# A change to a kernel

A Trainium2 kernel in Tile. Each change is traced through the code before it is run; then its result is given, and at the end why.

## The inputs

From the reference program:

~~~python
D_MODEL = 2048
BATCH = 1
SEQ = 256
DEPTH = 1
N_META = 16
CHUNK = 128
N_BRANCH = 4
BRANCH_W = D_MODEL // 4
EPS = 1e-6
LRU_BLOCKS = 8
LRU_BLOCK_DIM = BRANCH_W // LRU_BLOCKS
LRU_CONV = 4
LRU_PAD = (2, 1)
LRU_C = 8.0
HY_CONV = 3
HY_PAD = (1, 1)
HY_BANDS = 16
HY_EMB = 1 + 2 * HY_BANDS
HY_FFN = 64
HY_SIN_FREQ = 1.0
HY_DECAY_MIN = 3.07
HY_DECAY_MAX = 15.35
HY_FILTER_SCALE = 0.004
RET_HEADS = 4
RET_DK = BRANCH_W // RET_HEADS
RET_DV = BRANCH_W // RET_HEADS
ROPE_BASE = 10000.0
HG_HEADS = 4
HG_EXPAND = BRANCH_W // HG_HEADS
D_FF = -(-8 * D_MODEL // (3 * 256)) * 256
GATE_COLS = N_BRANCH * D_MODEL
MIX_COLS = 14 * BRANCH_W
N_IN_COLS = MIX_COLS + GATE_COLS
F32 = jnp.float32
kernel_name = "hybrid_rglru_hyena_retention_hgrn2_encoder"
~~~

The reference program's inputs, by name, type and shape:

~~~text
x: float32 [1, 256, 2048]
meta: float32 [16, 2048]
norm_mix: float32 [1, 2048]
norm_ffn: float32 [1, 2048]
w_in: float32 [1, 2048, 15360]
lru_conv_w: float32 [1, 4, 512]
lru_conv_b: float32 [1, 512]
lru_wa: float32 [1, 2, 8, 64, 64]
lru_ba: float32 [1, 2, 512]
lru_wx: float32 [1, 2, 8, 64, 64]
lru_bx: float32 [1, 2, 512]
lru_lambda: float32 [1, 2, 512]
hy_conv_w: float32 [1, 3, 1536]
hy_conv_b: float32 [1, 1536]
hy_w1: float32 [1, 33, 64]
hy_b1: float32 [1, 64]
hy_w2: float32 [1, 64, 64]
hy_b2: float32 [1, 64]
hy_w3: float32 [1, 64, 1024]
hy_decay: float32 [1, 1024]
hy_bias: float32 [1, 512]
hgrn_lb_logits: float32 [1, 512]
w_branch_out: float32 [1, 4, 512, 2048]
w_out: float32 [1, 2048, 2048]
ffn_w_gate: float32 [1, 2048, 5632]
ffn_w_up: float32 [1, 2048, 5632]
ffn_w_down: float32 [1, 5632, 2048]
norm_final: float32 [2048]
~~~

## The kernel

This version passes the check below. Parts that the changes do not touch are left out, as marked.

~~~python
import math
from contextlib import ExitStack
import numpy as np
import concourse.bass as bass
import concourse.tile as tile
from concourse import mybir
from concourse.masks import make_identity
F32 = mybir.dt.float32
F32R = mybir.dt.float32r
U8 = mybir.dt.uint8
AF = mybir.ActivationFunctionType
ALU = mybir.AluOpType
PSUM = bass.MemoryType.PSUM
P = 128
D = 2048
SEQ = 256
META = 16
T = SEQ + META
LEAD = 48
W = 512
NW = 4
KT = D // P
EPS = 1e-6
NFREQ = 512
MIX = 14 * W
LEVELS = (64, 32, 16, 8, 4, 2, 1)
GU_HALF = (6, 5)
NS, NH, NT = 7, 6, 8
NPOOL = 2
NWARM = 40
WPAD = 64
WAHEAD = 250
MAGIC = 12582912.0
TWO_PI_1 = 6.28125
TWO_PI_2 = float(np.float32(2 * math.pi - TWO_PI_1))
BORDER = (1, 3, 2, 0)
C_AX, C_AG, C_BU, C_CQ, C_CK, C_CV, C_CG, C_DQ, C_DFF, C_DFB, C_DI, C_DG = 0, 1, 2, 5, 6, 7, 8, 9, 10, 11, 12, 13
def mix_chunks():
    pairs = lambda *cs: [((c, w), (c, w + 1)) for c in cs for w in (0, 2)]
    heads = lambda hp: [((c, 2 * hp), (c, 2 * hp + 1)) for c in (C_DFF, C_DFB, C_DQ, C_DI, C_DG)]
    return {"A": pairs(C_AX, C_AG), "B": [((C_BU + 1, w), (C_BU + 2, w)) for w in range(NW)] + pairs(C_BU),
            "C": pairs(C_CQ, C_CK, C_CV, C_CG), "D": heads(0), "E": heads(1)}
SCHED = "BBBBBCDDDDCBCDECEECCGEECCAGAAGAG"
PCOL = {}
_n = 0
for _name, _w in (("norm_mix", 16), ("ind", P), ("norm_ffn", 16), ("lcw", 16), ("lcb", 4), ("lba", 8), ("lbx", 8), ("lam", 8),
                  ("hcw", 36), ("hcb", 12), ("hbias", 4), ("lb", 4), ("b1", 1), ("b2", 1), ("dec", 8),
                  ("negt", 2), ("nyq", 1), ("fill", 48)):
    PCOL[_name] = _n
    _n += _w
NPAR = _n
def body(tc, a, out):
    nc = tc.nc
    V, G, A, PE = nc.vector, nc.gpsimd, nc.scalar, nc.tensor
    MUL, ADD, SUB = ALU.mult, ALU.add, ALU.subtract
    st = ExitStack()
    pool = lambda name, bufs=1, **k: st.enter_context(tc.tile_pool(name=name, bufs=bufs, **k))
# ... lines 58 to 63 left out
    def ps(name="ps", shape=(P, 512)):
        return psp.tile(list(shape), F32, tag="ps", name=name)
    par = const.tile([P, NPAR], F32, name="par")
    nc.sync.dma_start(par[:, :PCOL["norm_ffn"]], a["par"][:, :PCOL["norm_ffn"]])
    def pc(name, i=0, rows=P):
        return par[:rows, PCOL[name] + i:PCOL[name] + i + 1]
    ident = const.tile([P, P], F32, name="ident")
    make_identity(nc, ident)
    last = {}
    behind = {}
    def after(ins, prev):
        tc.add_manual_dep(ins.ins, prev.ins.name, mybir.DependencyInfo(
            mybir.DependencyClass.NoSync, mybir.DependencyReason.DATA), reason="order at the head")
    wpos = [0]
    first = []
    def piece(kt, cols, dst=None, skip=0):
        i = wpos[0]
        wpos[0] += 1
        with tc.high_priority(offset=WAHEAD if i >= 6 else 0):
            raw = rawp.tile([P, kt, cols], F32, tag="raw", name="raw")
            nc.sync.dma_start(raw, a["w"][i].rearrange("p (k n) -> p k n", k=kt))
            if dst:
                hi, lo = dst
            else:
                hi, lo = [p.tile([P, 1024 + WPAD], F32R, tag=x, name=x)[:, skip:skip + 1024]
                          .rearrange("p (k n) -> p k n", k=kt) for p, x in ((hip, "hi"), (lop, "lo"))]
            if i < NPOOL:
                for j in range(kt):
                    ins = G.tensor_scalar(hi[:, j], raw[:, j], 1.0, 0.0, op0=MUL, op1=ADD)
                    if "G" in last:
                        after(ins, last["G"])
                    ins = G.tensor_tensor(lo[:, j], raw[:, j], hi[:, j].bitcast(F32), op=SUB)
                    last["G"] = ins
            else:
                ins = A.copy(hi, raw)
                if i in behind:
                    after(ins, behind[i][0])
                ins = V.tensor_tensor(lo, raw, hi.bitcast(F32), op=SUB)
                if i in behind:
                    after(ins, behind[i][1])
            if i == 1:
                first.append(ins.ins)
        return hi, lo
    later = []
    def xs_gemm(xh, xl, kts, at=2):
        acc = [accp.tile([P, 512], F32, tag="acc", name=f"acc{t}") for t in range(2)]
# ... lines 110 to 124 left out
    def lut(*args, new=False, **kw):
        ins = A.activation(*args, **kw)
        if new or not group:
            group.append([])
            del group[:-2]
        group[-1].append(ins.ins)
        if len(group) > 1:
            for prev in group[-2]:
                tc.add_manual_dep(ins.ins, prev.name, mybir.DependencyInfo(
                    mybir.DependencyClass.NoSync, mybir.DependencyReason.DATA), reason="table order")
        return ins
    def split(hi, lo, src):
        A.copy(hi, src)
        V.tensor_sub(lo, src, hi.bitcast(F32))
    def rsqrt(dst, ssum, scale):
        V.tensor_scalar(dst, ssum, scale, EPS, op0=MUL, op1=ADD)
        A.activation(dst, dst, AF.Sqrt)
        V.reciprocal(dst, dst)
    np_ = pool("n")
    nh, nl = [np_.tile([P, KT, LEAD + T], F32R, tag=x, name=x)[:, :, LEAD:] for x in ("nh", "nl")]
    gp = pool("g", 12)
    def half(name):
        return gp.tile([P, 512], F32, tag="half", name=name)
    ph1 = ExitStack()
    zp = ph1.enter_context(tc.tile_pool(name="z", bufs=1))
    mx = ExitStack()
    poolm = lambda name, bufs=1, **k: mx.enter_context(tc.tile_pool(name=name, bufs=bufs, **k))
    mc = poolm("mc")
    mp = poolm("mp")
    def S(name, *dims, rows=P, dt=F32):
        return mp.tile([rows, *dims], dt, tag="S", name=name, bufs=NS)
    def H(name, *dims, rows=P, dt=F32):
        if math.prod(dims) <= 512:
            return gp.tile([rows, *dims], dt, tag="half", name=name)
        return mp.tile([rows, *dims], dt, tag="H", name=name, bufs=NH)
    def TT(name, *dims, rows=P, dt=F32):
        return mp.tile([rows, *dims], dt, tag="T", name=name, bufs=NT)
    def tiny(name, *dims, rows=P, dt=F32):
        return mp.tile([rows, *dims], dt, tag="tiny", name=name, bufs=8)
    mlp = H("mlp", 128 + T, rows=64)
    f2 = mc.tile([P, T], F32, name="f2")
    def sine(dst, src, bias):
        x = TT("sx", T, rows=64)
        k = TT("sk", T, rows=64)
        V.tensor_scalar(x, src, bias, None, op0=ADD)
        V.tensor_scalar(k, x, 1.0 / (2 * math.pi), MAGIC, op0=MUL, op1=ADD)
        V.tensor_scalar(k, k, -MAGIC, None, op0=ADD)
        for c in (TWO_PI_1, TWO_PI_2):
            V.scalar_tensor_tensor(x, k, -c, x, op0=MUL, op1=ADD)
        V.tensor_scalar(x, x, 3.1415925, -3.1415925, op0=ALU.min, op1=ALU.max)
        A.activation(dst, x, AF.Sin)
    def sines():
        G.dma_start(mlp, a["mlp"])
        p1 = ps("pf1")
        PE.matmul(p1[:64, :T], mlp[:33, 0:64], mlp[:33, 128:], start=True, stop=True)
        f1 = TT("f1", T, rows=64)
        sine(f1, p1[:64, :T], pc("b1", rows=64))
        p2 = ps("pf2")
        PE.matmul(p2[:64, :T], mlp[:, 64:128], f1, start=True, stop=True)
        sine(f2[:64], p2[:64, :T], pc("b2", rows=64))
        G.memset(f2[64:], 0.0)
    warm = tiny("warm", 1)
    V.memset(warm, 1.0)
    A.activation(warm, warm, AF.Sqrt)
    xm = TT("xm", 256)
    nc.sync.dma_start(xm, a["meta"].rearrange("t (p c) -> (t p) c", p=8))
    xts = []
    for t in range(2):
        halves = [zp.tile([P, 1024], F32, tag=f"z{2 * t + i}", name=f"x{t}_{i}") for i in range(2)]
        for i in range(2):
            nc.sync.dma_start(halves[i], a["x"][t * P:t * P + P, i * 1024:i * 1024 + 1024])
        xts.append(halves)
    nc.sync.dma_start(par[:, PCOL["norm_ffn"]:], a["par"][:, PCOL["norm_ffn"]:])
    ss = tiny("ss", 3, 4)
    rs = tiny("rs", 3)
    def quarter(g, q):
        return xts[g][q // 2][:, q % 2 * 512:q % 2 * 512 + 512]
    dump = H("dump", 256)
    A.activation(dump, xm, AF.Square, accum_out=ss[:, 2, 0:1])
# ... lines 204 to 232 left out
    def rescale(q):
        for t in range(2):
            x, r = quarter(t, q), rs[:, t:t + 1]
            if t == 0:
                ins = A.activation(x, x, AF.Copy, scale=r)
            else:
                ins = V.tensor_scalar(x, x, r, None, op0=MUL)
            after(ins, last["AV"[t]])
            last["AV"[t]] = ins
# ... lines 242 to 256 left out
    def late(eng, ins):
        tc.add_manual_dep(ins.ins, anchor[eng].ins.name, mybir.DependencyInfo(
            mybir.DependencyClass.NoSync, mybir.DependencyReason.DATA), reason="after the norm")
    zl = [zp.tile([P, NW, SEQ], F32R, tag=f"z{b}", name=f"zl{b}") for b in range(4)]
    zh = [zp.tile([P, NW, SEQ], F32R, tag=f"z{4 + b}", name=f"zh{b}") for b in range(4)]
    lbw = mc.tile([P, 2, NW], F32, name="lbw")
    sp = mc.tile([P, 2, 8], F32, name="sp")
    adec = mc.tile([P, 8], F32, name="adec")
    masks = mc.tile([P, len(LEVELS), P], U8, name="masks")
    lower = mc.tile([P, 4, P], F32, name="lower")
    late(1, V.memset(lower, 1.0))
    V.memset(lower[:, :, 0:1], 0.0)
    def mix_chunk(t0):
        acc = [accp.tile([P, T], F32, tag="acc", name=f"mix{c}") for c in range(2)]
        for q in range(4):
            wh, wl = piece(4, 256, skip=16 if t0 else 0)
            for j in range(4):
                k = 4 * q + j
                for c in range(2):
                    s = slice(c * P, c * P + P)
                    o = acc[c][:, t0:T]
                    PE.matmul(o, wh[:, j, s], nh[:, k, t0:T], start=(k == 0), stop=False)
                    PE.matmul(o, wh[:, j, s], nl[:, k, t0:T], start=False, stop=False)
                    PE.matmul(o, wl[:, j, s], nh[:, k, t0:T], start=False, stop=(k == KT - 1))
        return acc
    def put_z(b, w, n, z):
        split(zh[b][:, w:w + n], zl[b][:, w:w + n], z)
    def conv3(dst, src, ct, t0):
        n = T - t0
        w = lambda k: pc("hcw", 3 * ct + k)
        A.activation(dst, src[:, t0:T], AF.Identity, scale=w(1), bias=pc("hcb", ct))
        d0 = 0 if t0 else 1
        V.scalar_tensor_tensor(dst[:, d0:], src[:, t0 + d0 - 1:T - 1], w(0), dst[:, d0:], op0=MUL, op1=ADD)
        V.scalar_tensor_tensor(dst[:, :n - 1], src[:, t0 + 1:T], w(2), dst[:, :n - 1], op0=MUL, op1=ADD)
    spec = [mc.tile([P, 2, W], F32, name=f"spec{f}") for f in range(2)]
    wrap = mc.tile([P, NW, 31], F32, name="wrap")
    fwd = [x.rearrange("p (t a) b -> p t (a b)", t=2) for x in (zh[2], zl[2])]
    def mm3(o, w, x, start, stop):
        for i, (a_, b_) in enumerate(((0, 0), (0, 1), (1, 0))):
            PE.matmul(o, w[a_], x[b_], start=start and i == 0, stop=stop and i == 2)
    def filters():
        sines()
        late(0, A.activation(adec, par[:, PCOL["dec"]:PCOL["dec"] + 8], AF.Abs))
        w3 = S("w3", 1024)
        G.dma_start(w3, a["hy_w3"])
        dec = S("dec", 1024)
        G.dma_start(dec, a["hy_decay"].partition_broadcast(P))
        A.activation(dec, dec, AF.Abs)
        fwd_t = S("fwd_t", 2, NFREQ)
        G.dma_start(fwd_t, a["dft"])
        split(fwd[0], fwd[1], fwd_t)
        hs = [H(f"hs{t}", W) for t in range(2)]
        hd = [H(f"hd{t}", W) for t in range(2)]
        hb = [H(f"hb{t}", W) for t in range(2)]
        for t in range(2):
            e = S("fe", 1024)
            A.activation(e, dec, AF.Exp, scale=pc("negt", t))
            for hf in range(2):
                pf = ps("pf3")
                PE.matmul(pf, f2[:, t * P:t * P + P], w3[:, hf * 512:hf * 512 + 512], start=True, stop=True)
                dst = e[:, 0:512] if hf == 0 else hb[t]
                V.tensor_tensor(dst, pf, e[:, hf * 512:hf * 512 + 512], op=MUL)
            if t == 0:
                V.memset(hb[0][0:1, :], 0.0)
            V.tensor_tensor(hs[t], e[:, 0:512], hb[t], op=ADD)
            V.tensor_tensor(hd[t], e[:, 0:512], hb[t], op=SUB)
        for s in range(4):
            pk = ps("pk")
            if s % 2 == 0:
                src = []
                for x in hs if s == 0 else hd:
                    src.append((H("hh", W, dt=F32R), H("hl", W, dt=F32R)))
                    split(*src[-1], x)
            for t in range(2):
                mm3(pk, [f[:, t, s * P:s * P + P] for f in fwd], src[t], t == 0, t == 1)
                if s == 2 and t == 0:
                    for j in range(2):
                        PE.matmul(pk[0:1, :], pc("nyq"), hb[j], start=False, stop=False)
            A.copy(spec[s % 2][:, s // 2], pk)
        tail = tiny("trow", 31)
        G.dma_start(tail, a["trow"].partition_broadcast(P))
        pw = ps("pw")
        for c in range(8):
            PE.matmul(pw[:, c * 31:c * 31 + 31], w3[:, c * P:c * P + P], f2[:, T - 31:T], start=True, stop=True)
        ew = TT("ew", 8, 31)
        V.tensor_tensor(ew, adec[:, :, None].to_broadcast([P, 8, 31]), tail[:, None, :].to_broadcast([P, 8, 31]), op=MUL)
        A.activation(ew, ew, AF.Exp, scale=-1.0)
        V.tensor_tensor(ew, ew, pw[:, 0:248].rearrange("p (c l) -> p c l", c=8), op=MUL)
        V.memset(wrap, 0.0)
        V.tensor_copy(wrap[:, :, 15:31], ew[:, 0:4, 15:31])
        V.tensor_tensor(wrap[:, :, 16:31], wrap[:, :, 16:31], ew[:, 4:8, 14::-1], op=SUB)
    def mixer_b():
        u = S("u", NW, T)
        for w in range(NW):
            if w == 3:
                with tc.issue_after(first[0]):
                    filters()
            acc = yield 0
            x1 = TT("x1", T)
            conv3(x1, acc[0], NW + w, 0)
            vv = TT("vv", T)
            conv3(vv, acc[1], 2 * NW + w, 0)
            V.tensor_tensor(u[:, w], x1, vv, op=MUL)
        x0 = S("x0", NW, SEQ)
        for wp in range(2):
            acc = yield META - 2
            for c in range(2):
                conv3(x0[:, 2 * wp + c], acc[c], 2 * wp + c, META)
        inv_t = S("inv_t", 4, SEQ)
        G.dma_start(inv_t, a["idft"])
        inv = zh[0], zl[0]
        split(*inv, inv_t)
        fwd_m = H("fwd_m", NFREQ)
        G.dma_start(fwd_m, a["dftm"])
        fwdm = H("fwdm", NFREQ, dt=F32R)
        A.copy(fwdm, fwd_m)
        V.tensor_sub(fwdm[64:96], fwd_m[64:96], fwdm[64:96].bitcast(F32))
# ... lines 374 to 377 left out
        for t in range(3):
            pu = ps("pu")
            for w in range(NW):
                src = u[:, w, META + t * P:META + t * P + P] if t < 2 else um[:, w]
                PE.transpose(pu[:, w * P:w * P + P], src, ident)
            if t < 2:
                split(ut[0][:, t], ut[1][:, t], pu)
            else:
                A.copy(utm, pu)
                V.tensor_sub(utm[32:64], pu[32:64], utm[32:64].bitcast(F32))
        ys = []
        for f in range(2):
            pr = []
            for s in (f, f + 2):
                pu = ps("pd")
                for t in range(2):
                    mm3(pu, [f[:, t, s * P:s * P + P] for f in fwd], [x[:, t] for x in ut], t == 0, False)
                PE.matmul(pu, fwdm[:, s * P:s * P + P], utm, start=False, stop=True)
                pr.append(pu)
            y = [H(f"y{f}{i}", W) for i in range(2)]
            yp = [S(f"y{f}{x}", 2, W, dt=F32R) for x in "hl"]
# ... lines 399 to 407 left out
            if f == 0:
                G.tensor_copy(y[0][0:1], rr[0:1])
                G.tensor_copy(y[1][0:1], ii[0:1])
            for i in range(2):
                split(yp[0][:, i], yp[1][:, i], y[i])
            ys.append(yp)
        prod = S("prod", NW, META, META)
        win = bass.AP(tensor=wrap.tensor, offset=wrap.offset, ap=[list(wrap.ap[0]), [31, NW], [1, META], [1, META]])
        V.tensor_tensor(prod, win, u[:, :, META - 1::-1][:, :, None, :].to_broadcast([P, NW, META, META]), op=MUL)
        ycor = tiny("ycor", NW, META)
        V.tensor_reduce(ycor, prod, op=ADD, axis=mybir.AxisListType.X)
        for wp in range(2):
            z = H("zb", 2, SEQ)
            py = ps("py")
            for c in range(2):
                w = 2 * wp + c
                for s in range(4):
                    mm3(py[:, c * SEQ:c * SEQ + SEQ], [y[:, s // 2, w * P:w * P + P] for y in ys[s % 2]],
                        [x[:, s] for x in inv], s == 0, s == 3)
            for c in range(2):
                w = 2 * wp + c
                V.scalar_tensor_tensor(z[:, c], u[:, w, META:], pc("hbias", w), py[:, c * SEQ:c * SEQ + SEQ],
                                       op0=MUL, op1=ADD)
            wsl = slice(2 * wp, 2 * wp + 2)
            V.tensor_tensor(z[:, :, SEQ - META:], z[:, :, SEQ - META:], ycor[:, wsl], op=ADD)
            V.tensor_tensor(z, z, x0[:, wsl], op=MUL)
            put_z(1, 2 * wp, 2, z)
        yield
    def head_out(b, pos, gate, group, h0=0):
        n = len(pos)
        on = [H(f"on{i}", 4, P) for i in range(n)]
        rs = tiny("rsh", 4 * n)
        if group:
            mv = tiny("mv", 4 * n, 2)
            for i in range(4 * n):
                bs = tiny("bs", 6)
                V.bn_stats(bs, pos[i // 4][:, i % 4 * P:i % 4 * P + P])
                V.bn_aggr(mv[:, i], bs)
            rsqrt(rs, mv[:, :, 1], 1.0)
        else:
            ss = tiny("ssh", 4 * n)
            for i in range(4 * n):
                A.activation(on[i // 4][:, i % 4], pos[i // 4][:, i % 4 * P:i % 4 * P + P], AF.Square,
                             accum_out=ss[:, i:i + 1])
            rsqrt(rs, ss, 1.0 / P)
        for m in range(n):
            for j in range(4):
                i = 4 * m + j
                src = pos[m][:, j * P:j * P + P]
                if group:
                    V.tensor_scalar(on[m][:, j], src, mv[:, i, 0:1], rs[:, i:i + 1], op0=SUB, op1=MUL)
                else:
                    V.tensor_scalar(on[m][:, j], src, rs[:, i:i + 1], None, op0=MUL)
            pt = ps("pt")
            for j in range(4):
                PE.transpose(pt[:, j * P:j * P + P], on[m][:, j], ident)
            z = H("zz", 2, SEQ)
            V.tensor_tensor(z, pt.rearrange("p (h t) -> p h t", h=2), gate[:, 2 * m:2 * m + 2], op=MUL)
            put_z(b, h0 + 2 * m, 2, z)
    def silu(dst, src):
        n = dst.shape[-1]
        sg = TT("sg", n)
        A.activation(sg, src, AF.Sigmoid)
        V.tensor_tensor(dst, src, sg, op=MUL)
    ready = []
    def mixer_d(hp):
        if not ready:
            ready.append(True)
            with tc.issue_after(first[0]):
                logit = par[:, PCOL["lb"]:PCOL["lb"] + NW]
                late(1, V.tensor_tensor(lbw[:, 0], logit, logit, op=SUB))
                A.activation(lbw[:, 0], lbw[:, 0], AF.Exp)
                V.reciprocal(lbw[:, 1], lbw[:, 0])
# ... lines 481 to 487 left out
        acc = yield 0
# ... lines 489 to 492 left out
        fb = H("fb", 2, SEQ)
        acc = yield META
        for c in range(2):
            h = 2 * hp + c
            A.activation(fb[:, c], acc[c][:, META:], AF.Sigmoid)
            V.tensor_scalar(fb[:, c], fb[:, c], lbw[:, 1, h:h + 1], lbw[:, 0, h:h + 1], op0=MUL, op1=ADD)
        q = H("q", 2, SEQ)
        acc = yield META
        for c in range(2):
            silu(q[:, c], acc[c][:, META:])
        vi = H("vi", 2, T)
        acc = yield 0
        for c in range(2):
            A.copy(vi[:, c], acc[c])
        gt = H("gt", 2, SEQ)
        acc = yield META
        for c in range(2):
            silu(gt[:, c], acc[c][:, META:])
        bs = H("bs", 4, P)
        A.activation(bs.rearrange("p (h c) t -> p h (c t)", h=2), ff[:, :, META:], AF.Ln)
        bm = tiny("bm", 2, META)
        A.activation(bm, ff[:, :, 0:META], AF.Ln)
# ... lines 515 to 528 left out
        kb = H("kb", 2, SEQ)
        V.tensor_scalar(kb, fb, -1.0, 1.0, op0=MUL, op1=ADD)
        kfs = kf[:, :, META:]
        vt = H("vt", 2, 2 * P)
        vtm = H("vtm", 2 * P)
        pv = ps("pv")
        for c in range(2):
# ... lines 536 to 548 left out
        for i in range(4):
            s = slice(i * P, i * P + P)
            PE.matmul(psd[:, s], ksf[:, s], qf[:, s], start=True, stop=True)
        A.copy(sc.rearrange("p c n -> p (c n)"), psd)
        for li, m in enumerate(LEVELS):
            nb = 512 // (2 * m)
            ex = S("ex", 2, 512)
            blk = lambda t: t.rearrange("p (n t) -> p n t", t=2 * m)
# ... lines 557 to 572 left out
            for i in range(4):
                s = slice(i * P, i * P + P)
                PE.matmul(pl[:, s], qk[:, 1, s], qk[:, 0, s], start=True, stop=True)
            V.copy_predicated(sc, masks[:, li][:, None, :].to_broadcast([P, 4, P]),
                              pl.rearrange("p (c n) -> p c n", c=4))
        hc = lambda t, c: t.rearrange("p (h c) t -> p h c t", h=2)[:, :, c]
        cx = [TT(f"cx{i}", 2, P) for i in range(5)]
        V.tensor_tensor(ptot, ptot, hc(pe, 0)[:, :, P - 1:P], op=ADD)
        V.tensor_tensor(cx[0], ptot.to_broadcast([P, 2, P]), hc(pe, 0), op=SUB)
# ... lines 582 to 597 left out
        V.tensor_tensor(km[:, 1], km[:, 0], btot.to_broadcast([P, 2, META]), op=ADD)
        A.activation(km, km, AF.Exp)
        V.tensor_tensor(km, km, kf[:, :, 0:META][:, None].to_broadcast([P, 2, 2, META]), op=MUL)
        sx = H("sx_", 4, P)
        px = ps("px")
        pm = ps("pm")
        for c in range(2):
            PE.matmul(px[:, (2 * c) * P:(2 * c + 1) * P], cx[4][:, c], cx[0][:, c], start=True, stop=True)
            PE.matmul(px[:, (2 * c + 1) * P:(2 * c + 2) * P], cx[3][:, c], cx[2][:, c], start=True, stop=True)
            PE.matmul(pm[:, (2 * c) * P:(2 * c + 1) * P], kmp[:, 0, c], cx[1][:, c], start=True, stop=True)
            PE.matmul(pm[:, (2 * c + 1) * P:(2 * c + 2) * P], kmp[:, 1, c], cx[2][:, c], start=True, stop=True)
        A.copy(sx.rearrange("p c n -> p (c n)"), px)
        sm = H("sm", 4, P)
        A.copy(sm.rearrange("p c n -> p (c n)"), pm)
        po = ps("po")
        for c in range(2):
            for t in range(2):
                i = 2 * c + t
                o = po[:, i * P:i * P + P]
                PE.matmul(o, sc[:, i], vt[:, t, c * P:c * P + P], start=True, stop=False)
                PE.matmul(o, sx[:, i], vt[:, 1 - t, c * P:c * P + P], start=False, stop=False)
                PE.matmul(o, sm[:, i], vtm[:, c * P:c * P + P], start=False, stop=True)
        head_out(3, [po], gt, False, 2 * hp)
        yield
    def mixer_c():
        rope = H("rope", 2, T)
        with tc.issue_after(first[0]):
            G.dma_start(rope, a["rope"])
        def rotate(x, n):
            y = S("rot", NW, n)
            G.dma_start(y[0:64], x[64:128])
            G.dma_start(y[64:128], x[0:64])
            cs = rope[:, 0, T - n:][:, None, :].to_broadcast([P, NW, n])
            sn = rope[:, 1, T - n:][:, None, :].to_broadcast([P, NW, n])
            V.tensor_tensor(x, x, cs, op=MUL)
            V.tensor_tensor(y, y, sn, op=MUL)
            V.tensor_tensor(x, x, y, op=ADD)
        cq = S("cq", NW, SEQ)
        for hp in range(2):
            acc = yield META
            for c in range(2):
                A.copy(cq[:, 2 * hp + c], acc[c][:, META:])
        rotate(cq, SEQ)
        ck = S("ck", NW, T)
        for hp in range(2):
            acc = yield 0
            for c in range(2):
                A.copy(ck[:, 2 * hp + c], acc[c])
        rotate(ck, T)
        cv = S("cv", NW, T)
        for hp in range(2):
            acc = yield 0
            for c in range(2):
                A.copy(cv[:, 2 * hp + c], acc[c])
        vt = S("cvt", 2, W)
        vtm = H("cvtm", W)
        for t0, dst in ((META, vt[:, 0]), (META + P, vt[:, 1]), (0, vtm)):
            pv = ps("pv")
            for h in range(NW):
                PE.transpose(pv[:, h * P:h * P + P], cv[:, h, t0:t0 + P], ident)
            A.copy(dst, pv)
        cg = S("cg", NW, SEQ)
        for hp in range(2):
            acc = yield META
            for c in range(2):
                silu(cg[:, 2 * hp + c], acc[c][:, META:])
        pos = []
        for hp in range(2):
            po = ps("poc")
            for c in range(2):
                h = 2 * hp + c
                dm = H("dm", 2, SEQ)
                G.dma_start(dm, a["decay"][:, h])
                dmm = TT("dmm", SEQ)
                G.dma_start(dmm, a["decaym"][:, h])
                pc_ = ps("psc")
                for t in range(2):
                    PE.matmul(pc_[:, t * SEQ:t * SEQ + SEQ], ck[:, h, META + t * P:META + t * P + P], cq[:, h],
                              start=True, stop=True)
                pcm = ps("pscm")
                PE.matmul(pcm[:, 0:SEQ], ck[:, h, 0:P], cq[:, h], start=True, stop=True)
                V.tensor_tensor(dm, pc_.rearrange("p (t n) -> p t n", t=2), dm, op=MUL)
                V.tensor_tensor(dmm, pcm[:, 0:SEQ], dmm, op=MUL)
                for t in range(2):
                    o = po[:, (2 * c + t) * P:(2 * c + t + 1) * P]
                    i = slice(t * P, t * P + P)
                    v_ = slice(h * P, h * P + P)
                    PE.matmul(o, dm[:, 0, i], vt[:, 0, v_], start=True, stop=False)
                    PE.matmul(o, dm[:, 1, i], vt[:, 1, v_], start=False, stop=False)
                    PE.matmul(o, dmm[:, i], vtm[:, v_], start=False, stop=True)
            pos.append(po)
        head_out(2, pos, cg, True)
        yield
    def mixer_a():
        with tc.issue_after(first[0]):
            lam = par[:, PCOL["lam"]:PCOL["lam"] + 8]
            s1, s2, s3 = tiny("s1", 8), tiny("s2", 8), tiny("s3", 8)
            late(0, A.activation(s1, lam, AF.Abs))
            A.activation(s1, s1, AF.Exp, scale=-1.0)
            V.tensor_scalar(s2, s1, 2.0, None, op0=ADD)
# ... lines 698 to 704 left out
            V.tensor_tensor(s3, s3, s1, op=MUL)
            late(1, V.tensor_scalar(s2, lam, -1.0, 0.0, op0=MUL, op1=ALU.max))
            V.scalar_tensor_tensor(s3, s3, 2.0, s2, op0=MUL, op1=ADD)
            V.tensor_scalar(sp[:, 0], s3, 8.0, None, op0=MUL)
# ... lines 709 to 712 left out
        xc = S("xc", NW, T)
        for wp in range(2):
            acc = yield 0
            for c in range(2):
                w = 2 * wp + c
                tap_ = lambda k: pc("lcw", 4 * w + k)
                o = xc[:, w]
                A.activation(o, acc[c], AF.Identity, scale=tap_(2), bias=pc("lcb", w))
                V.scalar_tensor_tensor(o[:, 2:], acc[c][:, :T - 2], tap_(0), o[:, 2:], op0=MUL, op1=ADD)
                V.scalar_tensor_tensor(o[:, 1:], acc[c][:, :T - 1], tap_(1), o[:, 1:], op0=MUL, op1=ADD)
                V.scalar_tensor_tensor(o[:, :T - 1], acc[c][:, 1:], tap_(3), o[:, :T - 1], op0=MUL, op1=ADD)
        rr, gg = [], []
        for d in range(2):
            t0 = META * d
            n = T - t0
            r = S(f"r{d}", NW, n)
            g = S(f"gi{d}", NW, n)
            for w in range(NW):
                for j, (dst, bias) in enumerate(((r, "lba"), (g, "lbx"))):
                    pg = ps("pg")
                    PE.matmul(pg[:, :n], lruw[d][:, 2 * w + j], xc[:, w, t0:], start=True, stop=True)
                    lut(dst[:, w], pg[:, :n], AF.Sigmoid, bias=pc(bias, NW * d + w), new=(d == w == j == 0))
            V.tensor_tensor(g, g, xc[:, :, t0:], op=MUL)
            rr.append(r)
            gg.append(g)
        aas = []
        for d in range(2):
            r, n = rr[d], T - META * d
            aa = S(f"aa{d}", NW, n)
            aas.append(aa)
            for w in range(NW):
                i = NW * d + w
                lut(aa[:, w], r[:, w], AF.Exp, scale=sp[:, 1, i:i + 1], new=(d == w == 0))
                lut(r[:, w], r[:, w], AF.Tanh, scale=sp[:, 0, i:i + 1])
            for w in range(NW):
                sq = TT("sq", n)
                V.tensor_tensor(sq, aa[:, w], aa[:, w], op=MUL)
                V.scalar_tensor_tensor(r[:, w], sq, 1.0, r[:, w], op0=ADD, op1=MUL)
        for d in range(2):
            lut(rr[d], rr[d], AF.Sqrt, new=(d == 0))
        for d in range(2):
            g, aa = gg[d], aas[d]
            V.tensor_tensor(g, g, rr[d], op=MUL)
            for w in range(NW):
                o = (slice(None), w, slice(None, None, -1 if d else 1))
                V.tensor_tensor_scan(g[o], aa[o], g[o], 0.0, op0=MUL, op1=ADD)
        hsum = gg[1]
        V.tensor_tensor(hsum, hsum, gg[0][:, :, META:], op=ADD)
        for wp in range(2):
            acc = yield META
            z = H("za", 2, SEQ)
            for c in range(2):
                lut(z[:, c], acc[c][:, META:], AF.Gelu_apprx_tanh, new=(wp == c == 0))
            V.tensor_tensor(z, z, hsum[:, 2 * wp:2 * wp + 2], op=MUL)
            put_z(0, 2 * wp, 2, z)
        yield
    sigs = {}
    nsh, nsl = nh[:, :, META:], nl[:, :, META:]
    def gate(d, b, first=False):
        acc = xs_gemm(nsh, nsl, range(KT))
        for t in range(2):
            s = half("sig")
            lut(s, acc[t], AF.Sigmoid, new=first and t == 0)
            sigs[d, b, t] = s
    mixers = {"A": mixer_a(), "B": mixer_b(), "C": mixer_c(), "D": mixer_d(0), "E": mixer_d(1)}
    wants = {}
    border = iter(BORDER)
    for m in SCHED:
        if m == "G":
            gate(0, next(border))
        else:
            if m not in wants:
                wants[m] = next(mixers[m])
            wants[m] = mixers[m].send(mix_chunk(wants[m]))
    mx.close()
    mgp = ph1.enter_context(tc.tile_pool(name="mg", bufs=3))
    mtp = ph1.enter_context(tc.tile_pool(name="mt", bufs=1))
    mth = mtp.tile([P, KT, SEQ], F32R, name="mth")
    mtl = mtp.tile([P, KT, SEQ], F32R, name="mtl")
    def up(d):
        mg = [mgp.tile([P, 512], F32, tag="mg", name="mg") for _ in range(2)]
        for i, b in enumerate(BORDER):
            acc = xs_gemm(zh[b], zl[b], range(NW))
            for t in range(2):
                s = sigs.pop((d, b, t))
                if i == 0:
                    V.tensor_tensor(mg[t], acc[t], s, op=MUL)
                else:
                    V.tensor_tensor(s, acc[t], s, op=MUL)
                    G.tensor_tensor(mg[t], mg[t], s, op=ADD)
        def turn(t):
            pt = ps("ptm")
            for j in range(4):
                PE.transpose(pt[:, j * P:j * P + P], mg[t][:, j * P:j * P + P], ident)
            o = (slice(None), slice(4 * d, 4 * d + 4), slice(t * P, t * P + P))
            split(mth[o], mtl[o], pt.rearrange("p (k n) -> p k n", k=4))
# ... lines 809 to 814 left out
    n2h = np_.tile([P, KT, SEQ], F32R, tag="nh", name="n2h")
    n2l = np_.tile([P, KT, SEQ], F32R, tag="nl", name="n2l")
    ssum = const.tile([P, 2, 2, 4], F32, name="ssum")
    rstd = const.tile([P, 2, 2], F32, name="rstd")
    hh = {}
    def sumsq(i, t, d):
        dump = half("dump")
        A.activation(dump, hh[t, d], AF.Square, accum_out=ssum[:, i, t, d:d + 1])
    def norm(i):
        V.tensor_reduce(rstd[:, i], ssum[:, i], op=ADD, axis=mybir.AxisListType.X)
        rsqrt(rstd[:, i], rstd[:, i], 1.0 / D)
    for d in range(4):
        acc = xs_gemm(mth, mtl, range(KT))
# ... lines 828 to 832 left out
        def turn(d, kp):
            pt = ps("pt2")
            for j in range(2):
                for t in range(2):
                    c = (2 * kp + j) * P
                    PE.transpose(pt[:, j * SEQ + t * P:j * SEQ + t * P + P], hh[t, d][:, c:c + P], ident)
            for j in range(2):
                k = 4 * d + 2 * kp + j
                src = pt[:, j * SEQ:j * SEQ + SEQ]
                A.activation(n2h[:, k], src, AF.Copy, scale=pc("norm_ffn", k))
                V.scalar_tensor_tensor(n2l[:, k], src, pc("norm_ffn", k), n2h[:, k].bitcast(F32), op0=MUL, op1=SUB)
# ... lines 844 to 849 left out
    hidh = [hid_p.tile([P, 4 * n, SEQ], F32R, tag=f"hid{i}h", name=f"hidh{i}") for i, n in enumerate(GU_HALF)]
    hidl = [hid_p.tile([P, 4 * n, SEQ], F32R, tag=f"hid{i}l", name=f"hidl{i}") for i, n in enumerate(GU_HALF)]
# ... lines 852 to 854 left out
        def turn(t, s):
            pt = ps("pth")
            for j in range(4):
                PE.transpose(pt[:, j * P:j * P + P], s[:, j * P:j * P + P], ident)
            o = (slice(None), slice(4 * c, 4 * c + 4), slice(t * P, t * P + P))
            split(hidh[part][o], hidl[part][o], pt.rearrange("p (k n) -> p k n", k=4))
# ... lines 861 to 865 left out
    def add(acc, t, d, last):
        V.tensor_tensor(hh[t, d], acc, hh[t, d], op=ADD)
        if last:
            sumsq(1, t, d)
            G.tensor_tensor(hh[t, d], hh[t, d], nf[:, d * 512:d * 512 + 512], op=MUL)
    def down(part, ds):
        for d in ds:
            acc = xs_gemm(hidh[part], hidl[part], range(4 * GU_HALF[part]))
            for t in range(2):
                add(acc[t], t, d, part == 1)
    def finish(t):
        r = rstd[:, 1, t:t + 1]
        V.tensor_reduce(r, ssum[:, 1, t], op=ADD, axis=mybir.AxisListType.X)
        rsqrt(r, r, 1.0 / D)
        for d in range(4):
            if d % 2:
                A.activation(hh[t, d], hh[t, d], AF.Copy, scale=r)
            else:
                V.tensor_scalar(hh[t, d], hh[t, d], r, None, op0=MUL)
            nc.sync.dma_start(out[t * P:t * P + P, d * 512:d * 512 + 512], hh[t, d])
# ... lines 886 to 891 left out
    nf = pool("nf").tile([P, D], F32, name="nf")
# ... lines 893 to 896 left out
    held = [[p.tile([P, m, 2, 512], F32R, tag=tag + x, name="held") for p, m, tag in
             ((hid_p, 6, "hid0"), (np_, n - 6, "n"))] for x in "hl"]
    held = [h[0][:, i] if i < 6 else h[1][:, i - 6] for i in range(n) for h in held]
    for i in range(n):
        piece(2, 512, dst=(held[2 * i], held[2 * i + 1]))
    for t in range(2):
        acc = accp.tile([P, 512], F32, tag="acc", name="last")
# ... lines 904 to 918 left out
    pos = n / f32(T - 1)
# ... lines 920 to 943 left out
    dec = np.zeros((T, 4, SEQ))
# ... lines 945 to 955 left out
def cols(v):
    v = np.asarray(v)
    return v.reshape(-1, P).T
def pack(inp):
# ... lines 960 to 962 left out
    ws = []
    def rows(w, kt):
        g = w.shape[0] // (P * kt)
        ws.append(w.reshape(g, kt, P, w.shape[1]).transpose(0, 2, 1, 3).reshape(g, P, kt * w.shape[1]))
    wg = w_in[:, MIX:]
    wb = inp["w_branch_out"][0]
    def w_gates(d, bs=BORDER):
        for b in bs:
            rows(wg[:, b * D + d * 512:b * D + d * 512 + 512], 2)
# ... lines 972 to 978 left out
    def w_up(d):
        for b in BORDER:
            rows(wb[b][:, d * 512:d * 512 + 512], 2)
# ... lines 982 to 987 left out
    def w_gu(c):
        rows(inp["ffn_w_gate"][0][:, c * 512:c * 512 + 512], 2)
        rows(inp["ffn_w_up"][0][:, c * 512:c * 512 + 512], 2)
    def w_down(part):
        r0 = 0 if part == 0 else 512 * GU_HALF[0]
        for d in range(4):
            rows(inp["ffn_w_down"][0][r0:r0 + 512 * GU_HALF[part], d * 512:d * 512 + 512], 2)
# ... lines 995 to 1001 left out
    par = np.zeros((P, NPAR), np.float32)
    def put(name, v):
        par[:v.shape[0], PCOL[name]:PCOL[name] + v.shape[1]] = v
# ... lines 1005 to 1034 left out
    mlp = np.zeros((64, 128 + T), np.float32)
# ... lines 1036 to 1041 left out
def kernel(**inputs):
# ... lines 1043 to 1046 left out
    for name, v in pack(inputs).items():
        arrays[f"in_{name}_dram"] = v
        args[name] = nc.dram_tensor(f"in_{name}_dram", v.shape, mybir.dt.from_np(v.dtype), kind="ExternalInput").ap()
    out = nc.dram_tensor("out_0_dram", (SEQ, D), F32, kind="ExternalOutput").ap()
# ... lines 1051 to 1055 left out
~~~

## The check

Each version is built for the chip and then run in the instruction-level simulator with its race detector on. The run must end, and the outputs must be finite and agree with the reference within bounds. A version can fail by a data race, a semaphore race, a deadlock, NaN or inf, wrong values, a read of memory that it has not written, or a refusal by the build. The simulator fills memory that was never written with NaN and refuses most reads of bytes that still belong to an earlier tile. Tile gives a tile its slot at its first write; tiles of one tag take their slots in the order in which the code first writes them, while other ready work may be reordered; a deadlock over slots is found when the kernel is built.

## Change 1, to the kernel above

~~~diff
--- before.py
+++ after.py
@@ -29,6 +29,7 @@
 NPOOL = 2
 NWARM = 40
 WPAD = 64
+RATE = 1.4
 WAHEAD = 250
 MAGIC = 12582912.0
 TWO_PI_1 = 6.28125
@@ -40,7 +41,7 @@
     heads = lambda hp: [((c, 2 * hp), (c, 2 * hp + 1)) for c in (C_DFF, C_DFB, C_DQ, C_DI, C_DG)]
     return {"A": pairs(C_AX, C_AG), "B": [((C_BU + 1, w), (C_BU + 2, w)) for w in range(NW)] + pairs(C_BU),
             "C": pairs(C_CQ, C_CK, C_CV, C_CG), "D": heads(0), "E": heads(1)}
-SCHED = "BBBBBCDDDDCBCDECEECCGEECCAGAAGAG"
+SCHED = "BBBBBCDDDDCBCDECEECCEECCAAGGGAAG"
 PCOL = {}
 _n = 0
 for _name, _w in (("norm_mix", 16), ("ind", P), ("norm_ffn", 16), ("lcw", 16), ("lcb", 4), ("lba", 8), ("lbx", 8), ("lam", 8),
@@ -74,9 +75,28 @@
     def after(ins, prev):
         tc.add_manual_dep(ins.ins, prev.ins.name, mybir.DependencyInfo(
             mybir.DependencyClass.NoSync, mybir.DependencyReason.DATA), reason="order at the head")
+    mixers, wants, busy, credit = {}, {}, [], [0.0]
+    def go(m, acc=None):
+        r = mixers[m].send(acc)
+        if r is not None and r < 0:
+            credit[0] += r
+            if m not in busy:
+                busy.append(m)
+        else:
+            wants[m] = r
+            if m in busy:
+                busy.remove(m)
+    def beside():
+        credit[0] = min(credit[0] + RATE, 2 * RATE)
+        while busy and credit[0] > 0:
+            go(busy[0])
+    def through(m):
+        while m in busy:
+            go(m)
     wpos = [0]
     first = []
     def piece(kt, cols, dst=None, skip=0):
+        beside()
         i = wpos[0]
         wpos[0] += 1
         with tc.high_priority(offset=WAHEAD if i >= 6 else 0):
@@ -173,16 +193,6 @@
             V.scalar_tensor_tensor(x, k, -c, x, op0=MUL, op1=ADD)
         V.tensor_scalar(x, x, 3.1415925, -3.1415925, op0=ALU.min, op1=ALU.max)
         A.activation(dst, x, AF.Sin)
-    def sines():
-        G.dma_start(mlp, a["mlp"])
-        p1 = ps("pf1")
-        PE.matmul(p1[:64, :T], mlp[:33, 0:64], mlp[:33, 128:], start=True, stop=True)
-        f1 = TT("f1", T, rows=64)
-        sine(f1, p1[:64, :T], pc("b1", rows=64))
-        p2 = ps("pf2")
-        PE.matmul(p2[:64, :T], mlp[:, 64:128], f1, start=True, stop=True)
-        sine(f2[:64], p2[:64, :T], pc("b2", rows=64))
-        G.memset(f2[64:], 0.0)
     warm = tiny("warm", 1)
     V.memset(warm, 1.0)
     A.activation(warm, warm, AF.Sqrt)
@@ -295,16 +305,28 @@
         for i, (a_, b_) in enumerate(((0, 0), (0, 1), (1, 0))):
             PE.matmul(o, w[a_], x[b_], start=start and i == 0, stop=stop and i == 2)
     def filters():
-        sines()
-        late(0, A.activation(adec, par[:, PCOL["dec"]:PCOL["dec"] + 8], AF.Abs))
-        w3 = S("w3", 1024)
-        G.dma_start(w3, a["hy_w3"])
-        dec = S("dec", 1024)
-        G.dma_start(dec, a["hy_decay"].partition_broadcast(P))
+        with tc.issue_after(first[0]):
+            G.dma_start(mlp, a["mlp"])
+            late(0, A.activation(adec, par[:, PCOL["dec"]:PCOL["dec"] + 8], AF.Abs))
+            w3 = S("w3", 1024)
+            G.dma_start(w3, a["hy_w3"])
+            dec = S("dec", 1024)
+            G.dma_start(dec, a["hy_decay"].partition_broadcast(P))
+            fwd_t = S("fwd_t", 2, NFREQ)
+            G.dma_start(fwd_t, a["dft"])
+        p1 = ps("pf1")
+        PE.matmul(p1[:64, :T], mlp[:33, 0:64], mlp[:33, 128:], start=True, stop=True)
+        f1 = TT("f1", T, rows=64)
+        sine(f1, p1[:64, :T], pc("b1", rows=64))
+        yield -2.4
+        p2 = ps("pf2")
+        PE.matmul(p2[:64, :T], mlp[:, 64:128], f1, start=True, stop=True)
+        sine(f2[:64], p2[:64, :T], pc("b2", rows=64))
+        G.memset(f2[64:], 0.0)
+        yield -2.4
         A.activation(dec, dec, AF.Abs)
-        fwd_t = S("fwd_t", 2, NFREQ)
-        G.dma_start(fwd_t, a["dft"])
         split(fwd[0], fwd[1], fwd_t)
+        yield -1.2
         hs = [H(f"hs{t}", W) for t in range(2)]
         hd = [H(f"hd{t}", W) for t in range(2)]
         hb = [H(f"hb{t}", W) for t in range(2)]
@@ -320,6 +342,7 @@
                 V.memset(hb[0][0:1, :], 0.0)
             V.tensor_tensor(hs[t], e[:, 0:512], hb[t], op=ADD)
             V.tensor_tensor(hd[t], e[:, 0:512], hb[t], op=SUB)
+            yield -2.6
         for s in range(4):
             pk = ps("pk")
             if s % 2 == 0:
@@ -333,6 +356,7 @@
                     for j in range(2):
                         PE.matmul(pk[0:1, :], pc("nyq"), hb[j], start=False, stop=False)
             A.copy(spec[s % 2][:, s // 2], pk)
+            yield -1.2 if s % 2 == 0 else -0.1
         tail = tiny("trow", 31)
         G.dma_start(tail, a["trow"].partition_broadcast(P))
         pw = ps("pw")
@@ -349,8 +373,7 @@
         u = S("u", NW, T)
         for w in range(NW):
             if w == 3:
-                with tc.issue_after(first[0]):
-                    filters()
+                yield from filters()
             acc = yield 0
             x1 = TT("x1", T)
             conv3(x1, acc[0], NW + w, 0)
@@ -366,6 +389,7 @@
         G.dma_start(inv_t, a["idft"])
         inv = zh[0], zl[0]
         split(*inv, inv_t)
+        yield -1.2
         fwd_m = H("fwd_m", NFREQ)
         G.dma_start(fwd_m, a["dftm"])
         fwdm = H("fwdm", NFREQ, dt=F32R)
@@ -385,6 +409,7 @@
             else:
                 A.copy(utm, pu)
                 V.tensor_sub(utm[32:64], pu[32:64], utm[32:64].bitcast(F32))
+            yield -0.7
         ys = []
         for f in range(2):
             pr = []
@@ -408,14 +433,17 @@
             if f == 0:
                 G.tensor_copy(y[0][0:1], rr[0:1])
                 G.tensor_copy(y[1][0:1], ii[0:1])
+            yield -3.9
             for i in range(2):
                 split(yp[0][:, i], yp[1][:, i], y[i])
             ys.append(yp)
+            yield -1.2
         prod = S("prod", NW, META, META)
         win = bass.AP(tensor=wrap.tensor, offset=wrap.offset, ap=[list(wrap.ap[0]), [31, NW], [1, META], [1, META]])
         V.tensor_tensor(prod, win, u[:, :, META - 1::-1][:, :, None, :].to_broadcast([P, NW, META, META]), op=MUL)
         ycor = tiny("ycor", NW, META)
         V.tensor_reduce(ycor, prod, op=ADD, axis=mybir.AxisListType.X)
+        yield -2.0
         for wp in range(2):
             z = H("zb", 2, SEQ)
             py = ps("py")
@@ -432,6 +460,7 @@
             V.tensor_tensor(z[:, :, SEQ - META:], z[:, :, SEQ - META:], ycor[:, wsl], op=ADD)
             V.tensor_tensor(z, z, x0[:, wsl], op=MUL)
             put_z(1, 2 * wp, 2, z)
+            yield -2.2
         yield
     def head_out(b, pos, gate, group, h0=0):
         n = len(pos)
@@ -443,6 +472,8 @@
                 bs = tiny("bs", 6)
                 V.bn_stats(bs, pos[i // 4][:, i % 4 * P:i % 4 * P + P])
                 V.bn_aggr(mv[:, i], bs)
+                if i % 4 == 3:
+                    yield -1.6
             rsqrt(rs, mv[:, :, 1], 1.0)
         else:
             ss = tiny("ssh", 4 * n)
@@ -464,6 +495,7 @@
             z = H("zz", 2, SEQ)
             V.tensor_tensor(z, pt.rearrange("p (h t) -> p h t", h=2), gate[:, 2 * m:2 * m + 2], op=MUL)
             put_z(b, h0 + 2 * m, 2, z)
+            yield -2.4
     def silu(dst, src):
         n = dst.shape[-1]
         sg = TT("sg", n)
@@ -529,6 +561,7 @@
         kb = H("kb", 2, SEQ)
         V.tensor_scalar(kb, fb, -1.0, 1.0, op0=MUL, op1=ADD)
         kfs = kf[:, :, META:]
+        yield -3.6
         vt = H("vt", 2, 2 * P)
         vtm = H("vtm", 2 * P)
         pv = ps("pv")
@@ -550,6 +583,7 @@
             s = slice(i * P, i * P + P)
             PE.matmul(psd[:, s], ksf[:, s], qf[:, s], start=True, stop=True)
         A.copy(sc.rearrange("p c n -> p (c n)"), psd)
+        yield -0.4
         for li, m in enumerate(LEVELS):
             nb = 512 // (2 * m)
             ex = S("ex", 2, 512)
@@ -575,6 +609,7 @@
                 PE.matmul(pl[:, s], qk[:, 1, s], qk[:, 0, s], start=True, stop=True)
             V.copy_predicated(sc, masks[:, li][:, None, :].to_broadcast([P, 4, P]),
                               pl.rearrange("p (c n) -> p c n", c=4))
+            yield -3.4
         hc = lambda t, c: t.rearrange("p (h c) t -> p h c t", h=2)[:, :, c]
         cx = [TT(f"cx{i}", 2, P) for i in range(5)]
         V.tensor_tensor(ptot, ptot, hc(pe, 0)[:, :, P - 1:P], op=ADD)
@@ -598,6 +633,7 @@
         V.tensor_tensor(km[:, 1], km[:, 0], btot.to_broadcast([P, 2, META]), op=ADD)
         A.activation(km, km, AF.Exp)
         V.tensor_tensor(km, km, kf[:, :, 0:META][:, None].to_broadcast([P, 2, 2, META]), op=MUL)
+        yield -4.0
         sx = H("sx_", 4, P)
         px = ps("px")
         pm = ps("pm")
@@ -617,7 +653,8 @@
                 PE.matmul(o, sc[:, i], vt[:, t, c * P:c * P + P], start=True, stop=False)
                 PE.matmul(o, sx[:, i], vt[:, 1 - t, c * P:c * P + P], start=False, stop=False)
                 PE.matmul(o, sm[:, i], vtm[:, c * P:c * P + P], start=False, stop=True)
-        head_out(3, [po], gt, False, 2 * hp)
+        yield -0.1
+        yield from head_out(3, [po], gt, False, 2 * hp)
         yield
     def mixer_c():
         rope = H("rope", 2, T)
@@ -638,12 +675,14 @@
             for c in range(2):
                 A.copy(cq[:, 2 * hp + c], acc[c][:, META:])
         rotate(cq, SEQ)
+        yield -3.6
         ck = S("ck", NW, T)
         for hp in range(2):
             acc = yield 0
             for c in range(2):
                 A.copy(ck[:, 2 * hp + c], acc[c])
         rotate(ck, T)
+        yield -3.8
         cv = S("cv", NW, T)
         for hp in range(2):
             acc = yield 0
@@ -656,6 +695,7 @@
             for h in range(NW):
                 PE.transpose(pv[:, h * P:h * P + P], cv[:, h, t0:t0 + P], ident)
             A.copy(dst, pv)
+            yield -0.1
         cg = S("cg", NW, SEQ)
         for hp in range(2):
             acc = yield META
@@ -678,6 +718,7 @@
                 PE.matmul(pcm[:, 0:SEQ], ck[:, h, 0:P], cq[:, h], start=True, stop=True)
                 V.tensor_tensor(dm, pc_.rearrange("p (t n) -> p t n", t=2), dm, op=MUL)
                 V.tensor_tensor(dmm, pcm[:, 0:SEQ], dmm, op=MUL)
+                yield -1.0
                 for t in range(2):
                     o = po[:, (2 * c + t) * P:(2 * c + t + 1) * P]
                     i = slice(t * P, t * P + P)
@@ -686,7 +727,7 @@
                     PE.matmul(o, dm[:, 1, i], vt[:, 1, v_], start=False, stop=False)
                     PE.matmul(o, dmm[:, i], vtm[:, v_], start=False, stop=True)
             pos.append(po)
-        head_out(2, pos, cg, True)
+        yield from head_out(2, pos, cg, True)
         yield
     def mixer_a():
         with tc.issue_after(first[0]):
@@ -733,6 +774,7 @@
                     PE.matmul(pg[:, :n], lruw[d][:, 2 * w + j], xc[:, w, t0:], start=True, stop=True)
                     lut(dst[:, w], pg[:, :n], AF.Sigmoid, bias=pc(bias, NW * d + w), new=(d == w == j == 0))
             V.tensor_tensor(g, g, xc[:, :, t0:], op=MUL)
+            yield -1.3
             rr.append(r)
             gg.append(g)
         aas = []
@@ -748,6 +790,7 @@
                 sq = TT("sq", n)
                 V.tensor_tensor(sq, aa[:, w], aa[:, w], op=MUL)
                 V.scalar_tensor_tensor(r[:, w], sq, 1.0, r[:, w], op0=ADD, op1=MUL)
+            yield -3.0
         for d in range(2):
             lut(rr[d], rr[d], AF.Sqrt, new=(d == 0))
         for d in range(2):
@@ -756,6 +799,7 @@
             for w in range(NW):
                 o = (slice(None), w, slice(None, None, -1 if d else 1))
                 V.tensor_tensor_scan(g[o], aa[o], g[o], 0.0, op0=MUL, op1=ADD)
+            yield -3.8
         hsum = gg[1]
         V.tensor_tensor(hsum, hsum, gg[0][:, :, META:], op=ADD)
         for wp in range(2):
@@ -774,16 +818,18 @@
             s = half("sig")
             lut(s, acc[t], AF.Sigmoid, new=first and t == 0)
             sigs[d, b, t] = s
-    mixers = {"A": mixer_a(), "B": mixer_b(), "C": mixer_c(), "D": mixer_d(0), "E": mixer_d(1)}
-    wants = {}
+    mixers.update({"A": mixer_a(), "B": mixer_b(), "C": mixer_c(), "D": mixer_d(0), "E": mixer_d(1)})
     border = iter(BORDER)
     for m in SCHED:
         if m == "G":
             gate(0, next(border))
         else:
             if m not in wants:
-                wants[m] = next(mixers[m])
-            wants[m] = mixers[m].send(mix_chunk(wants[m]))
+                go(m)
+            through(m)
+            go(m, mix_chunk(wants[m]))
+    for m in mixers:
+        through(m)
     mx.close()
     mgp = ph1.enter_context(tc.tile_pool(name="mg", bufs=3))
     mtp = ph1.enter_context(tc.tile_pool(name="mt", bufs=1))
~~~

### Trace

1. Hunks, in order.
 - `RATE = 1.4` is added. `SCHED` moves the gate chunks to `...AAGGGAAG`.
 - `go`, `beside` and `through` are added. `piece` calls `beside()` first, so suspended mixers emit code inside another mixer's weight chunk.
 - `sines` is folded into `filters`, which becomes a generator. It touches w3, dec, fwd_t and e (tag S), f1 (tag T), tag ps, and fwd, which is `zh[2]`/`zl[2]`.
 - Mixer B gets negative yields after the split of inv, after each transpose group, around each spectral product, after ycor and after each z.
 - `head_out` becomes a generator and its callers use `yield from`.
 - Mixers D, C and A get negative yields between their stages.
 - The main loop calls `go(m)`, `through(m)`, then `go(m, mix_chunk(...))`. A last loop drains every mixer before `mx.close()`.

2. Generator protocol. The first `go(m)` sends None to a fresh generator, which is legal. A negative result puts m in `busy`; 0, META or META - 2 goes to `wants`, and a bare `yield` gives None and ends the busy state. In `go(m, mix_chunk(wants[m]))`, `beside` may advance other mixers while the argument is built. Mixer m itself is not busy then, since `through(m)` ran, so a chunk cannot be sent to a wrong yield. This closes.

3. Counts in SCHED: B 6, C 8, D 5, E 5, A 4 and G 4, as before, 32 letters. Whether the packed weights follow the string is in a left-out part of pack; nothing is assumed about it.

4. Filters. The third B chunk (index 2) enters `filters`, whose first block runs under `issue_after(first[0])`. `first` was filled at piece 1. No yield sits inside that block. At index 3 `through("B")` emits the rest before the chunk. mlp is loaded before p1 reads it, and f2 rows 64 to 127 are memset before pf3 reads them. The first block writes w3, dec and fwd_t; with u that makes four S tiles, then e makes at most five. This closes.

5. Are z buffers overwritten while B still reads them? fwd is `zh[2]`/`zl[2]`, and C writes them only in `head_out(2, ...)`, after its eighth chunk at index 23. inv is `zh[0]`/`zl[0]`, written by A from index 29 on. B stands first in `busy` from index 11, and its later yields sum to about 20 credits against 5.6 per chunk, so it is finished in code well before 23. This closes.

6. Credit by hand.
 - Before index 3 the cap 2.8 has been reached; the first filter yield leaves 0.4.
 - `through` subtracts 2.4 + 1.2 + 2.6 + 2.6 + 1.2 + 0.1 + 1.2 + 0.1 = 11.4, giving -11.0.
 - Index 3 ends at -5.4, index 4 at 0.2, index 5 and later at the cap 2.8.
 - Index 10 (C, second cq chunk): `rotate(cq, SEQ)`, then `yield -3.6`, leaving -0.8 with C busy.
 - Index 11 (B): the first piece gives 0.6, and C is resumed. It reaches `acc = yield 0` and leaves `busy`. Later pieces bring 2.8. The send writes x0, runs `split(*inv, inv_t)` and yields -1.2, leaving 1.6 with B busy.

7. Index 12 (C, first ck chunk).
 - Piece 1: credit is capped at 2.8. B runs three transpose groups (2.1, 1.4, 0.7), then the f = 0 product, and yields -3.9, leaving -3.2.
 - Pieces 2 and 3: -1.8 and -0.4.
 - Piece 4: 1.0. B emits the split into y0h and y0l and yields -1.2, leaving -0.2.
 - The chunk is then sent to C: `A.copy(ck[:, 2 * hp + c], acc[c])` first writes ck, a tile of tag S.

8. Index 13 (D, fifth chunk).
 - Piece 1: 1.2. B emits the f = 1 product and yields, leaving -2.7.
 - Piece 2: -1.3. Piece 3: 0.1. B emits `split(yp[0][:, i], yp[1][:, i], y[i])` for f = 1, the first writes of y1h and y1l.

9. Does tag S have room there? `NS` is 7. Tiles first written and still to be read are:
 - u, read by `scalar_tensor_tensor` in the z loop;
 - x0, read by `V.tensor_tensor(z, z, x0[:, wsl], op=MUL)`;
 - cq, read by the pc_ matmuls after index 23;
 - ck, whose second half comes only at index 15;
 - y0h, y0l, y1h, y1l.
 That is eight. inv_t and rot are dead, as are w3, dec, fwd_t and e.

10. The old order resolves against the constant. There B ran whole at index 11 with only cq from C: u, x0, cq and four y tiles make seven. prod is then an eighth, but the py matmuls do not read ycor or prod, so they can run ahead, release the y tiles and let prod in. That escape must be tested for y1l as well.

11. Which of the seven holders can be released before y1l is written?
 - y0h and y0l: py runs s = 0..3 with `ys[s % 2]`. s = 2 reads y0 and comes after s = 1 in the same accumulation on the same PSUM region. `mm3` at s = 1 reads `w[1]`, which is y1l. Not before.
 - y1h: read by the same matmuls, as is y1l. Not before.
 - u and x0: their last reads are in z, which needs py, hence y1l.
 - cq: read with ck after `rotate(ck, T)`. That call's `S("rot", NW, n)` is first written after index 15, later in tag order than y1l. Not before.
 - ck: the same rotation. Not before.
 Every holder waits on y1l, and y1l waits on a holder. Moving the resume to piece 4 would leave the same set, since ck precedes it and the rotation of ck follows it.

12. Remaining places, briefly. The order edges in `lut` run from later code to earlier code, so alone they form no cycle. In C, po stays open across `yield -1.0`; the number of ps slots is left out, so nothing is claimed. Any S tile that D holds in its left-out lines could only add pressure. RATE and the yield values are plain floats used while the code is emitted, so no operand becomes illegal.

13. Weighing. The one definite fault is slot exhaustion of tag S: eight mutually dependent tiles over seven slots, fixed by code order and independent of timing. It is met when the kernel is built, before any value or race could show. The forecast is a deadlock over slots, around y1l with ck already holding a slot.

Verdict before the run: it deadlocks (chance of passing: 5 in 100).

### Result

The version deadlocked.

~~~text
DeadlockException: Deadlock detected!
Tile y1l_2211 (needed by I-2283, InstTensorTensor from kernel.py::158) is waiting for a slot of tag 'S' of pool 'mp' (bufs=7); all of that tag's slots are held by ck_1870, cq_1095, u_297, x0_964, y0h_2050, y0l_2051, y1h_2210.
Tile mix0_3018 (needed by I-3026, InstMatmult from kernel.py::288) is waiting for a slot of tag 'acc' of pool 'acc' (bufs=4); all of that tag's slots are held by mix0_2731, mix0_2858, mix1_2732, mix1_2859.
Tile hi_3142 (needed by I-3144, InstTensorCopy from kernel.py::118) is waiting for a slot of tag 'hi' (without tag= or offset=, a tile's tag is its name) of pool 'hi' (bufs=3); all of that tag's slots are held by hi_3022, hi_3067, hi_3097.
Tile raw_3279 (needed by I-3280, InstDMACopy from kernel.py::104) is waiting for a slot of tag 'raw' (without tag= or offset=, a tile's tag is its name) of pool 'raw' (bufs=4); all of that tag's slots are held by raw_3140, raw_3174, raw_3204, raw_3249.
If the tiles on a line above must be live at the same time, raise bufs= for their tag or give some of them another tag.
  line 1097, in kernel: with tile.TileContext(nc, schedule_with_timeline_sim=True) as tc:
~~~

## Trying a fix

Steps 9 and 11 found this: `y1l_2211` waits on the seven S slots held by `ck_1870`, `cq_1095`, `u_297`, `x0_964`, `y0h_2050`, `y0l_2051` and `y1h_2210`. Suspended mixers must finish before a chunk's receiver opens new tiles; draining all covers D, E and C too.

~~~diff
--- before.py
+++ after.py
@@ -828,5 +828,8 @@
                 go(m)
             through(m)
-            go(m, mix_chunk(wants[m]))
+            acc = mix_chunk(wants[m])
+            for other in list(busy):
+                through(other)
+            go(m, acc)
     for m in mixers:
         through(m)
~~~

All four y tiles and `prod` now precede `ck`, so u, x0, cq and the y tiles make seven, and `py` can run ahead and release slots for `prod`. The stages of different mixers keep the passing kernel's order, while `beside` still emits them between the next chunk's pieces. No space is added. The moved gates, whose `sig` tiles now interleave with mixer A, and left-out packing remain the main risks; neither looks likely to fail. Chance of passing: 77 in 100.

The patched version passed the check.

The run confirms the cure in the simulator, not on a chip. The drain adds more order than the reported deadlock needs: by the count of slots, B before `ck` was enough, though that alone was not run. "Must" is too strong, and draining D, E and C was not tested alone. "Keep the passing kernel's order" is false: A's opening code now precedes C's tail. "Still emits" fails in part: credit, -11.7 after index 12, leaves D's whole tail to the drain. By the same count the drain also emits C's tail after index 23 and most of E's. A floor under `credit` was not tried.

## Why change 1 failed

The rule comes from the check's text: a slot is taken at the first write, and tiles of one tag are first written in code order, so no later `S` tile can go ahead to release a holder. Before the change, B ran whole after its last chunk, with only cq held from C: seven tiles over `NS` = 7. The `acc`, `hi` and `raw` lines are likely knock-on.

On a chip. The build stops while the instructions are being ordered, so no program exists and nothing reaches a chip.

The trace in hindsight. The trace reached the real cause. Steps 9 to 11 decided it and hold; the message names the same seven holders. The credit of steps 6 to 8 recounts as well. Step 3 left the packed weight order open: the patched version keeps the changed `SCHED` and passes, so the packing agrees with it. Step 12 left the ps slot count and D's unseen `S` tiles open; the reported holders include no D tile, and the patched version met no shortage of either, though its drains change what is held together. The trace named no second fault, and none showed.

To carry over. When a straight block becomes a generator resumed between another block's chunks, list for each shared tag the tiles that all open blocks keep live at every suspension, and compare that with `bufs`, testing whether any holder can be released before the waiting tile's first write.
